# A change to a kernel

A Trainium2 kernel in raw Bass. Each change is traced through the code before it is run; then its result is given, and at the end why.

## The inputs

From the reference program:

~~~python
D_MODEL = 1024
BATCH = 1
SEQ = 128
DEPTH = 1
DEC_BATCH = 1
DEC_SEQ = 256
PAST_LEN = 128
GRID_W = 64
D_SSM = 512
SSM_GROUP = 16
N_SSM_GROUPS = D_SSM // SSM_GROUP
SSM_STATE = 64
N_DIR = 2
D_GMLP = D_MODEL - D_SSM
GMLP_HEADS = 4
GMLP_HEAD_DIM = D_GMLP // GMLP_HEADS
CHUNK = 128
D_MIX = D_SSM + D_GMLP
D_IN = D_SSM + 2 * D_GMLP
N_EXPERTS = 16
N_EXPERT_GROUPS = 4
EXPERTS_PER_GROUP = N_EXPERTS // N_EXPERT_GROUPS
TOP_K = 2
D_EXPERT = 512
N_MOD = 6
EPS = 1e-6
DT_MIN = 1e-3
DT_MAX = 1e-1
kernel_name = "hybrid_s5_gmlp_grouped_moe_diffusion_step"
~~~

The reference program's inputs, by name, type and shape:

~~~text
x_prompt: float32 [1, 128, 1024]
x_sample: float32 [1, 256, 1024]
c: float32 [1, 1024]
state_ssm_re: float32 [1, 1, 2, 32, 64]
state_ssm_im: float32 [1, 1, 2, 32, 64]
c_ctx: float32 [1024]
norm1_w: float32 [1, 1024]
norm2_w: float32 [1, 1024]
w_mod: float32 [1, 1024, 6144]
b_mod: float32 [1, 6144]
w_in: float32 [1, 1024, 1536]
ssm_a_re: float32 [1, 2, 32, 64]
ssm_a_im: float32 [1, 2, 32, 64]
ssm_log_dt: float32 [1, 2, 32]
ssm_b_re: float32 [1, 2, 32, 64, 16]
ssm_b_im: float32 [1, 2, 32, 64, 16]
ssm_c_re: float32 [1, 2, 32, 16, 64]
ssm_c_im: float32 [1, 2, 32, 16, 64]
ssm_d: float32 [1, 512]
w_glu: float32 [1, 512, 512]
gmlp_ln_w: float32 [1, 512]
gmlp_ln_b: float32 [1, 512]
gmlp_w_s: float32 [1, 4, 128, 128]
gmlp_b_s: float32 [1, 4, 128]
w_out: float32 [1, 1024, 1024]
router_w: float32 [1024, 16]
router_b: float32 [16]
w_gate: float32 [1, 16, 1024, 512]
w_up: float32 [1, 16, 1024, 512]
w_down: float32 [1, 16, 512, 1024]
final_norm_w: float32 [1024]
~~~

## The kernel

This version passes the check below. Parts that the changes do not touch are left out, as marked.

~~~python
from contextlib import ExitStack
import concourse.bass as bass
from concourse import mybir
F32 = mybir.dt.float32
I32 = mybir.dt.int32
U32 = mybir.dt.uint32
ALU = mybir.AluOpType
ACT = mybir.ActivationFunctionType
AX = mybir.AxisListType
P = 128
D = 1024
KD = D // P
DS = 512
NT = 3
CH = 4
NC = 97
TOK = NC * CH
T0 = [0, 132, 260]
GP = 16
Q = 2 * GP
ROWS = 98
LAT = 33
HEADS = 4
NE = 16
DE = 512
PAIRS = 2 * NT * P
SORTED = PAIRS + P
UNIT = 4096
EPS = 1e-6
PI = 3.141592653589793
BIG = 1.0e30
class Steps:
    def __init__(self, eng, sem):
        self.eng, self.sem, self.n = eng, sem, 0
    def __call__(self, ins):
        ins.then_inc(self.sem, 1)
        self.n += 1
        return self.n
    def settle(self, n=None):
        self.eng.wait_ge(self.sem, self.n if n is None else n)
def build(nc, io):
    ctx = ExitStack()
    with ctx:
        sems = {}
        def S(name):
            if name not in sems:
                sems[name] = ctx.enter_context(nc.semaphore(name))
            return sems[name]
        arena = ctx.enter_context(nc.sbuf_tensor("arena", [P, 9 * UNIT + 16128], F32))
        n_i = ctx.enter_context(nc.sbuf_tensor("n_i", [P, NE], I32))
        off_i = ctx.enter_context(nc.sbuf_tensor("off_i", [P, NE], I32))
        pos_u = ctx.enter_context(nc.sbuf_tensor("pos_u", [P, 8], U32))
        wts = ctx.enter_context(nc.sbuf_tensor("wts", [P, 8], F32))
        psum = ctx.enter_context(nc.psum_tensor("psum", [P, 8, 512], F32))
        bank = [psum[:, i, :] for i in range(8)]
        def view(off, *dims):
            n = 1
            for x in dims:
                n *= x
            v = arena[:, off:off + n]
            if len(dims) == 2:
                v = v.rearrange("p (a b) -> p a b", a=dims[0])
            if len(dims) == 3:
                v = v.rearrange("p (a b c) -> p a b c", a=dims[0], b=dims[1])
            if len(dims) == 4:
                v = v.rearrange("p (a b c d) -> p a b c d", a=dims[0], b=dims[1], c=dims[2])
            return v
        def slot(s):
            return s * UNIT
        F = 9 * UNIT
        X = view(F, NT, D)
        h1T = view(F + 3072, KD, TOK)
        yT = h1T
        U = view(F + 6176, GP, NC)
        L = view(F + 7728, GP, P)
# ... lines 76 to 80 left out
        BT = view(slot(7), 2, Q, 16)
        Bb = view(slot(7) + 1024, 2, Q, 16)
        Cbd = view(slot(8) + 2048, 2, Q, 32)
        CA = view(slot(3), 2, Q, P)
        BB = [view(slot(5), Q, P), view(slot(2), Q, P)]
        rawB = arena[0:64, slot(6):slot(6) + 2048]
        rawC = arena[0:64, F + 7728:F + 7728 + 2048]
        CT = view(F + 9776, 2, Q, 16)
        prod1 = view(F + 10800, Q, 16)
        prod2 = view(F + 11312, Q, 16)
        Bt = view(slot(7), 2, Q, P)
        V = view(slot(5), 2 * ROWS, 32)
        prm = slot(6) + 2176
        lnw = view(prm, DS)
        lnb = view(prm + 512, DS)
        bsr = view(prm + 1024, HEADS, P)
        wsraw = view(slot(2), HEADS, P)
        wsT = view(slot(2) + 512, HEADS, P)
        wout = [view(slot(7), KD, 512), view(slot(8), KD, 512)]
        g1rows = view(F + 6176, 2, D)
        abrows = view(F + 9776, 2, 2, D)
        modrows = arena[0:96, F + 8736:F + 8864]
        g2rows = view(F + 10240, 2, D)
        h2 = view(slot(6), NT, D)
        h2T = view(F + 3072, KD, NT * P)
        hsr = view(slot(7), 6, D)
        hTs = view(F + 3072, KD, SORTED)
        ystage = view(F + 12288, D)
        actT = view(F + 13312, 4, P)
        sg = view(F + 13824, 2, P)
        picked = view(slot(3), NT, 2, D)
        fnw = view(slot(5), D)
        cur = [F + 14928]
        def small(*dims):
            n = 1
            for x in dims:
                n *= x
            v = view(cur[0], *dims)
            cur[0] += n
            assert cur[0] <= F + 16128
            return v
        ident = small(P)
        vecT = small(P)
        sil = small(KD, 2)
        modT = small(6, 2, KD)
        aff1 = small(2, KD)
        Tre = small(2, 2, GP)
        Tim = small(2, 2, GP)
        dt1, dt2 = small(2, 2, GP), small(2, 2, GP)
        pt1, pt2 = small(2, 2, GP), small(2, 2, GP)
        st = small(32)
        fin = small(2, Q)
        epsc = small(1)
        bnst, bnag = small(6), small(6)
        pc = [prm]
        def temp(*dims):
            n = 1
            for x in dims:
                n *= x
            v = view(pc[0], *dims)
            pc[0] += n
            assert pc[0] <= slot(7)
            return v
# ... lines 144 to 157 left out
        hsd = nc.dram_tensor("sorted_tokens", (SORTED, D), F32, kind="Internal").ap()
        modd = nc.dram_tensor("modulation_rows", (6, 2, D), F32, kind="Internal").ap()
        ysd = nc.dram_tensor("sorted_outputs", (SORTED, D), F32, kind="Internal").ap()
# ... lines 161 to 165 left out
        wd = io["w_down"][0].rearrange("e (k p) n -> p e k n", p=P)
        def mod_half(m, h):
            return ("mod", 2 * m + h, w_mod[:, :, m * D + h * 512:m * D + h * 512 + 512])
        def in_part(n):
            return ("in", n, w_in[:, :, n * 512:n * 512 + 512])
        units = [mod_half(0, 0), mod_half(0, 1), mod_half(1, 0), mod_half(1, 1), in_part(0), in_part(1), in_part(2)] \
            + [mod_half(m, h) for m in range(2, 6) for h in range(2)]
        RING = 2
        GROUPS = 3
        EROUNDS = NE // GROUPS
        def chunk_dst(t, b):
            return U[32 * t:32 * t + 32, b:GP:4, :]
        def chunk_src(t, b):
            return psum[32 * b:32 * b + 32, 0:4, 0:TOK].rearrange("p c (j t) -> p t c j", t=CH)[:, t, :, :]
        def eunits(g):
            return view(slot(3 * g), KD, 512), view(slot(3 * g + 1), KD, 512), view(slot(3 * g + 2), 4, D)
        router_w = view(slot(6) + 3840, KD, NE)
        rbrow = view(slot(6) + 3968, NE)
        rc = [slot(6) + 3072]
        def rtemp(*dims):
            n = 1
            for x in dims:
                n *= x
            v = view(rc[0], *dims)
            rc[0] += n
            assert rc[0] <= slot(6) + 3840
            return v
# ... lines 193 to 201 left out
        FAM = "abc"
        block = ctx.enter_context(nc.Block())
        @block.sync
        def _(sp):
            def prologue_unit(i):
                if i >= RING:
                    sp.wait_ge(S("unit_used"), i - RING + 1)
                sp.dma_start(view(slot(i % RING), KD, 512), units[i][2]).then_inc(S(f"unit_in{i % RING}"), 16)
            sp.wait_ge(S("vec_in"), 5 * 16)
            prologue_unit(0)
# ... lines 212 to 223 left out
            sp.dma_start(wglu, io["w_glu"][0].rearrange("(k p) n -> p k n", p=P)).then_inc(S("wglu_in"), 16)
            sp.dma_start(lnw, io["gmlp_ln_w"][0].partition_broadcast(P)).then_inc(S("ln_in"), 16)
            sp.dma_start(lnb, io["gmlp_ln_b"][0].partition_broadcast(P)).then_inc(S("ln_in"), 16)
            sp.dma_start(bsr, io["gmlp_b_s"][0].partition_broadcast(P)).then_inc(S("ln_in"), 16)
            sp.wait_ge(S("bt_ready"), 16)
            sp.dma_start(wsraw, io["gmlp_w_s"][0].rearrange("h p q -> p h q")).then_inc(S("ws_in"), 16)
# ... lines 230 to 236 left out
            def load(g, e):
                for name, dst, w in zip(("gate", "up", "down"), eunits(g), (wg, wu, wd)):
                    if not isinstance(e, int) or e >= GROUPS:
                        for f in FAM:
                            if name == "gate":
                                sp.wait_ge(S(f"act_done_{f}"), (e - (GROUPS - 1)) * 4)
                            if name == "down":
                                sp.wait_ge(S(f"evac_v_{f}"), (e - (GROUPS - 1)) + 1)
                    src = w[:, e, :, :] if isinstance(e, int) else \
                        w[:, bass.ds(e, 1), :, :].rearrange("p o k n -> p (o k) n")
                    sp.dma_start(dst, src).then_inc(S(f"{name}_in{g}"), 16)
            sp.wait_ge(S("mod_rows_out"), 1)
            sp.dma_start(modd.rearrange("m s (k p) -> (m s k) p", p=P), modrows).then_inc(S("modd_in"), 16)
            sp.wait_ge(S("modd_in"), 16)
            sp.wait_ge(S("y_ready"), 4)
            sp.dma_start(g1rows.rearrange("p a b -> p (a b)"),
                         modd[2].rearrange("s d -> (s d)").partition_broadcast(P)).then_inc(S("g1_in"), 16)
            sp.wait_ge(S("states_copied"), 1)
            load(1, 1)
            sp.wait_ge(S("yt_done"), 4)
            for i, m in enumerate((4, 3)):
                sp.dma_start(abrows[:, i].rearrange("p a b -> p (a b)"),
                             modd[m].rearrange("s d -> (s d)").partition_broadcast(P)).then_inc(S("ab_in"), 16)
            sp.wait_ge(S("unit_used"), 15)
            load(0, 0)
            for t in range(6):
                if t == 0:
                    sp.wait_ge(S("tok_sent"), 16 * 7)
                sp.dma_start(hsr[:, t, :], hsd[t * P:(t + 1) * P, :]).then_inc(S(f"hs_in{t}"), 16)
            sp.wait_ge(S("hs_ready"), 12)
            sp.dma_start(g2rows.rearrange("p a b -> p (a b)"),
                         modd[5].rearrange("s d -> (s d)").partition_broadcast(P)).then_inc(S("g2_in"), 16)
            sp.wait_ge(S("routed"), 1)
            load(2, 2)
            with sp.Fori(1, EROUNDS) as r:
                for g in range(GROUPS):
                    load(g, r * GROUPS + g)
            load(0, NE - 1)
            for f in FAM:
                sp.wait_ge(S(f"evac_v_{f}"), NE - 2 + 1)
            sp.dma_start(fnw, io["final_norm_w"].partition_broadcast(P)).then_inc(S("fnw_in"), 16)
            sp.wait_ge(S("states_copied"), 1)
            for ri, name in enumerate(("out_re", "out_im")):
# ... lines 280 to 287 left out
        def _(pe):
            mm, tr = nc.tensor.matmul, nc.tensor.transpose
            pe.wait_ge(S("ident_ready"), 1)
            pe.wait_ge(S("vec_in"), 5 * 16)
            pe.wait_ge(S("d_in"), 4 * 16)
            tr(bank[7][:, 0:96], vrows[0:96, :], ident[0:96, 0:96]).then_inc(S("vec_ready"), 1)
            pe.wait_ge(S("a_in"), 4 * 16)
            tr(bank[6][:, 0:P], arow[:, :], ident[:, :])
            pe.wait_ge(S("adt_done"), 1)
            tr(bank[6][:, P:P + 64], adrow[0:64, :], ident[0:64, 0:64]).then_inc(S("acol_ready"), 1)
            def unit_wait(i):
                pe.wait_ge(S(f"unit_in{i % RING}"), 16 * (i // RING + 1))
                return view(slot(i % RING), KD, 512)
            def modulation(i, b):
                w = unit_wait(i)
                m, half = divmod(units[i][1], 2)
                for kk in range(4):
                    o = bank[b][:, 16 * m:16 * m + 16].rearrange("p (s k) -> p k s", s=2)[:, 4 * half + kk, :]
                    for k in range(KD):
                        last = mm(o, w[:, k, kk * P:(kk + 1) * P], sil[:, k, :], start=(k == 0), stop=(k == KD - 1))
                return last
            pe.wait_ge(S("sil_ready"), 1)
            for i in range(2):
                modulation(i, 5).then_inc(S("unit_used"), 1)
            pe.wait_ge(S("b_in"), 32)
            for h in range(16):
                last = tr(bank[h // 8][:, (h % 8) * 64:(h % 8) * 64 + 64],
                          rawB.rearrange("q (n h) -> q h n", h=16)[:, h, :], ident[0:64, 0:64])
            last.then_inc(S("bt_raw_ready"), 1)
            modulation(2, 5).then_inc(S("unit_used"), 1)
            pe.wait_ge(S("c_in"), 64)
            for h in range(16):
                last = tr(bank[2 + h // 8][:, (h % 8) * 64:(h % 8) * 64 + 64],
                          rawC[:, h * P:(h + 1) * P], ident[0:64, 0:64])
            last.then_inc(S("ct_raw_ready"), 1)
            modulation(3, 5).then_inc(S("unit_used"), 1)
            pe.wait_ge(S("xn_done"), 3)
            for k in range(KD):
                if k == 1:
                    pe.wait_ge(S("mod_a_copied"), 1)
                if k >= 2:
                    pe.wait_ge(S("h1_done"), k - 1)
                for t in range(NT):
                    last = tr(bank[4 + k % 2][:, T0[t]:T0[t] + P], xn[:, t, k * P:(k + 1) * P], ident[:, :])
                last.then_inc(S("xt_ready"), 1)
            def z_columns(w, c, out):
                for k in range(KD):
                    last = mm(out, w[:, k, c * P:(c + 1) * P], h1T[:, k, :], start=(k == 0), stop=(k == KD - 1))
                return last
            pe.wait_ge(S("h1_done"), KD)
            pe.wait_ge(S("gap_done"), 1)
            w = unit_wait(4)
            for c in range(4):
                pe.wait_ge(S("raw_copied"), 2)
                last = z_columns(w, c, bank[c][:, 0:TOK])
            last.then_inc(S("unit_used"), 1)
            pe.wait_ge(S("bb_done"), 1)
            pe.wait_ge(S("small_copied"), 2)
            for q in range(Q):
                out = bank[6 + q // 16][:, (q % 16) * 32:(q % 16) * 32 + 32]
# ... lines 348 to 360 left out
            for n in range(16):
                if n >= 4:
                    pe.wait_ge(S("v_copied"), n - 3)
                for ri in range(2):
                    for j in range(2):
# ... lines 366 to 370 left out
            for c in range(4):
                if c >= 2:
                    pe.wait_ge(S("ug_done"), c - 1)
                last = z_columns(w, c, bank[4 + c % 2][:, 0:TOK])
                last.then_inc(S("zu_ready") if c < 3 else S("unit_used"), 1)
            w = unit_wait(6)
            pe.wait_ge(S("lk_copied"), 1)
            for t in range(NT):
                b = (7, 4, 5)[t]
                if t > 0:
                    pe.wait_ge(S("ug_done"), t + 2)
                for k in range(KD):
                    last = mm(bank[b][:, :], h1T[:, k, T0[t]:T0[t] + P], w[:, k, :],
                              start=(k == 0), stop=(k == KD - 1))
                last.then_inc(S("zv_ready") if t < 2 else S("unit_used"), 1)
            pe.wait_ge(S("ws_in"), 16)
            pe.wait_ge(S("vg_done"), 2)
            for h in range(HEADS):
                last = tr(bank[4][:, h * P:(h + 1) * P], wsraw[:, h, :], ident[:, :])
            last.then_inc(S("ws_ready"), 1)
            pe.wait_ge(S("ws_copied"), 1)
            pe.wait_ge(S("vg_done"), 3)
            for t in range(NT):
                pe.wait_ge(S("vn_done"), t + 1)
                b = (7, 5, 6)[t]
                for h in range(HEADS):
                    last = mm(bank[b][:, h * P:(h + 1) * P], vn[:, t, h * P:(h + 1) * P], wsT[:, h, :],
                              start=True, stop=True)
                last.then_inc(S("spatial_ready"), 1)
            pe.wait_ge(S("lat_states"), 1)
            pe.wait_ge(S("ctx_states"), 1)
            pe.wait_ge(S("v_copied"), 16)
            for b in range(4):
                for c in range(4):
                    gp = 4 * c + b
                    out = bank[b][:, c * NC:(c + 1) * NC]
                    mm(out, L[:, gp, :], U[:, gp, :], start=True, stop=False)
                    for d in range(2):
                        for ri in range(2):
                            last = mm(out, CA[:, ri, d * GP + gp, :],
                                      V[:, d * ROWS + d:d * ROWS + d + NC, ri * GP + gp],
                                      start=False, stop=(d == 1 and ri == 1))
                last.then_inc(S("y_ready"), 1)
            pe.wait_ge(S("fin_done"), 1)
            tr(bank[4][0:64, 0:P], fin.rearrange("p a b -> p (a b)"), ident[:, :]).then_inc(S("states_ready"), 1)
            pe.wait_ge(S("yg_done"), 3)
            for i in range(7, 11):
                modulation(i, 5).then_inc(S("unit_used"), 1)
            pe.wait_ge(S("wglu_in"), 16)
            pe.wait_ge(S("g_done"), 16)
            for c in range(4):
                for k in range(4):
                    last = mm(bank[c][:, 0:TOK], wglu[:, k, c * P:(c + 1) * P], gT[:, k, :],
                              start=(k == 0), stop=(k == 3))
                last.then_inc(S("glu_ready"), 1)
            for i in range(11, 15):
                modulation(i, 5).then_inc(S("unit_used"), 1)
            pe.wait_ge(S("mod_b_done"), 1)
            tr(bank[7][0:96, 0:P], modT.rearrange("p m s k -> p (m s k)"), ident[:, :]).then_inc(S("mod_rows_ready"), 1)
            pe.wait_ge(S("yt_done"), 4)
            pe.wait_ge(S("wout_in"), 32)
            for n in range(6):
                if n == 0:
                    pe.wait_ge(S("yg_done"), 3)
                    pe.wait_ge(S("states_copied"), 1)
                    pe.wait_ge(S("mod_rows_out"), 1)
                if n >= 4:
                    pe.wait_ge(S("x1_done"), n - 3)
                t, h = divmod(n, 2)
                for k in range(KD):
                    last = mm(bank[4 + n % 4][:, :], yT[:, k, T0[t]:T0[t] + P], wout[h][:, k, :],
                              start=(k == 0), stop=(k == KD - 1))
                last.then_inc(S("wo_ready"), 1)
            for n in range(6):
                t, h = divmod(n, 2)
                pe.wait_ge(S("h2_done"), t + 1)
                if n >= 4:
                    pe.wait_ge(S("h2t_copied"), n - 3)
                for kk in range(4):
                    k = 4 * h + kk
                    last = tr(bank[n % 4][:, kk * P:(kk + 1) * P], h2[:, t, k * P:(k + 1) * P], ident[:, :])
# ... lines 452 to 482 left out
            def one_pass(f, e, g, width, start):
                wgt, wup, wdn = eunits(g)
                for j in range(4):
                    for c, w in ((0, wgt), (P, wup)):
                        for k in range(KD):
                            last = mm(bank[j][:, c:c + width], w[:, k, j * P:(j + 1) * P],
                                      hTs[:, k, bass.ds(start, width)], start=(k == 0), stop=(k == KD - 1))
                    last.then_inc(S(f"gu_ready_{f}"), 1)
            def down(f, e, g, width):
                wdn = eunits(g)[2]
                for h in range(2):
                    for j in range(4):
                        last = mm(bank[4 + h][0:width, :], actT[:, j, 0:width], wdn[:, j, h * 512:h * 512 + 512],
                                  start=(j == 0), stop=(j == 3))
                    last.then_inc(S(f"down_ready_{f}"), 1)
# ... lines 498 to 531 left out
        def _(act):
            A = nc.scalar.activation
# ... lines 534 to 545 left out
            act.wait_ge(S("phase_done"), 1)
            A(tp[5][:, :], adcol[:, 0, :], ACT.Exp).then_inc(S("trig_done"), 1)
            A(sincos_out, sincos_in, ACT.Sin).then_inc(S("trig_done"), 1)
            act.wait_ge(S("small_copied"), 1)
            A(sil.rearrange("p k s -> p s k"), vecT[:, 0:16].rearrange("p (s k) -> p s k", s=2),
              ACT.Silu).then_inc(S("sil_ready"), 1)
            act.wait_ge(S("x_in"), 48)
            for t in range(NT):
                n = a(A(xn[:, t, :], X[:, t, :], ACT.Square, accum_out=st[:, t:t + 1]))
            a.settle()
            A(st[:, 3:6], st[:, 0:3], ACT.Sqrt, bias=epsc[:, 0:1], scale=1.0 / D).then_inc(S("root_done"), 1)
            act.wait_ge(S("rstd_done"), 1)
            for t in range(NT):
                A(xn[:, t, :], X[:, t, :], ACT.Copy, scale=st[:, 6 + t:7 + t]).then_inc(S("xn_done"), 1)
            act.wait_ge(S("aff1_done"), 1)
            for k in range(KD):
                act.wait_ge(S("xt_ready"), k + 1)
                b = bank[4 + k % 2]
                A(h1T[:, k, 0:P], b[:, 0:P], ACT.Identity, bias=modT[:, 0, 0, k:k + 1], scale=aff1[:, 0, k:k + 1])
                A(h1T[:, k, T0[1]:TOK], b[:, T0[1]:TOK], ACT.Identity, bias=modT[:, 0, 1, k:k + 1],
                  scale=aff1[:, 1, k:k + 1]).then_inc(S("h1_done"), 1)
            act.wait_ge(S("unit_used"), 5)
            for b in range(2):
                for t in range(CH):
                    last = A(chunk_dst(t, b), chunk_src(t, b), ACT.Copy)
            last.then_inc(S("u_done_a"), 1)
            act.wait_ge(S("lk_ready"), 1)
# ... lines 573 to 579 left out
            for n in range(16):
                act.wait_ge(S("v_ready"), n + 1)
                dr, g0 = (2 * n) // GP, (2 * n) % GP
                for ri in range(2):
                    last = A(Vr[:, dr, ri, g0:g0 + 2, 1 - dr:1 - dr + NC],
                             bank[n % 4][:, 2 * ri * NC:2 * ri * NC + 2 * NC].rearrange("p (g j) -> p g j", g=2),
                             ACT.Copy)
                last.then_inc(S("v_copied"), 1)
            for c in range(4):
                act.wait_ge(S("zu_ready") if c < 3 else S("unit_used"), c + 1 if c < 3 else 6)
                A(ugT[:, c, :], bank[4 + c % 2][:, 0:TOK], ACT.Gelu_apprx_tanh).then_inc(S("ug_done"), 1)
            for t in range(NT):
                act.wait_ge(S("zv_ready") if t < 2 else S("unit_used"), t + 1 if t < 2 else 7)
                A(vn[:, t, :], bank[(7, 4, 5)[t]][:, :], ACT.Gelu_apprx_tanh).then_inc(S("vg_done"), 1)
            act.wait_ge(S("ln_var"), 1)
            A(st[:, 16:19], st[:, 12:15], ACT.Sqrt, bias=epsc[:, 0:1]).then_inc(S("ln_root"), 1)
            act.wait_ge(S("spatial_ready"), 3)
            for b in range(4):
                act.wait_ge(S("y_ready"), b + 1)
                for t in range(CH):
                    A(gT[32 * b:32 * b + 32, :, :].rearrange("p c (j t) -> p t c j", t=CH)[:, t, :, :],
                      bank[b][32 * t:32 * t + 32, 0:4 * NC].rearrange("p (c j) -> p c j", c=4),
# ... lines 602 to 611 left out
            for n in range(6):
                act.wait_ge(S("h2t_ready"), n + 1)
                t, h = divmod(n, 2)
                A(h2T[:, 4 * h:4 * h + 4, t * P:(t + 1) * P], bank[n % 4][:, :].rearrange("p (a b) -> p a b", a=4),
                  ACT.Copy).then_inc(S("h2t_copied"), 1)
            act.wait_ge(S("logits_ready"), 1)
            A(r1.rearrange("p a b -> p (a b)"), bank[4][:, 0:NT * NE], ACT.Exp, scale=-1.0).then_inc(S("exp_done"), 1)
            for n in range(0, 12, 2):
                act.wait_ge(S("hs_ready"), n + 1)
                t, h = divmod(n, 2)
                A(hTs[:, 4 * h:4 * h + 4, t * P:(t + 1) * P], bank[n % 4][:, :].rearrange("p (a b) -> p a b", a=4),
                  ACT.Copy).then_inc(S("hs_copied_a"), 1)
            act.wait_ge(S("int_done"), 1)
            act.wait_ge(S("tok_sent"), 16 * 7)
# ... lines 626 to 628 left out
            def one_pass(f, e, i, start):
# ... lines 630 to 638 left out
                else:
                    act.wait_ge(S("written_a" if f == "b" else "written_b"), (e + 2) * 16)
                A(ystage[:, 0:512], bank[4][:, :], ACT.Copy).then_inc(S(f"evac_a_{f}"), 1)
                act.wait_ge(S(f"evac_a_{f}"), e + 2)
                act.wait_ge(S(f"evac_v_{f}"), e + 2)
                act.dma_start(ysd[bass.ds(start + P * i, P), :], ystage[:, :]).then_inc(S(f"written_{f}"), 16)
            def expert(e):
                start = act.value_load(off_i[0:1, bass.ds(e, 1)], min_val=0, max_val=PAIRS)
                one_pass("a", e, 0, start)
                for i, f in enumerate("bc", 1):
                    n = act.value_load(n_i[0:1, bass.ds(e, 1)], min_val=0, max_val=NT * P)
                    with act.If(n > P * i):
                        start = act.value_load(off_i[0:1, bass.ds(e, 1)], min_val=0, max_val=PAIRS - P * i)
                        one_pass(f, e, i, start)
                    with act.Else():
                        act.sem_inc(S(f"silu_done_{f}"), 4)
                        act.sem_inc(S(f"evac_a_{f}"), 1)
                        act.sem_inc(S(f"written_{f}"), 16)
# ... lines 657 to 665 left out
        def _(dve):
            V_ = nc.vector
            d = Steps(dve, S("dve_own"))
            def v(ins):
                d(ins)
                d.settle()
# ... lines 672 to 675 left out
            tt(adrow[0:64, :].rearrange("q (t n) -> q t n", t=2), arow[0:64, :].rearrange("q (t n) -> q t n", t=2),
               dtr[0:64, 0:2].unsqueeze(2).broadcast_to([64, 2, 64]), ALU.mult).then_inc(S("adt_done"), 1)
            dve.wait_ge(S("vec_ready"), 1)
            cp(vecT[:, 0:96], bank[7][:, 0:96]).then_inc(S("small_copied"), 1)
            dve.wait_ge(S("acol_ready"), 1)
            d(cp(acol.rearrange("p a b -> p (a b)"), bank[6][:, 0:P]))
            d(cp(s0c.rearrange("p a b -> p (a b)"), bank[6][:, 64:P]))
            v(cp(adcol.rearrange("p a b -> p (a b)"), bank[6][:, P:P + 64]))
            dve.sem_inc(S("small_copied"), 1)
# ... lines 685 to 695 left out
            dve.wait_ge(S("root_done"), 1)
            V_.reciprocal(st[:, 6:9], st[:, 3:6]).then_inc(S("rstd_done"), 1)
            dve.wait_ge(S("trig_done"), 2)
            d(V_.memset(pw[:, 0, 0, :], 1.0))
# ... lines 700 to 702 left out
            def cmul(o, x, y):
                d(tt(tp[0][:, :], x[:, 0, :], y[:, 0, :], ALU.mult))
                d(tt(tp[1][:, :], x[:, 1, :], y[:, 1, :], ALU.mult))
                d(tt(tp[2][:, :], x[:, 0, :], y[:, 1, :], ALU.mult))
                v(tt(tp[3][:, :], x[:, 1, :], y[:, 0, :], ALU.mult))
                d(tt(o[:, 0, :], tp[0][:, :], tp[1][:, :], ALU.subtract))
                v(tt(o[:, 1, :], tp[2][:, :], tp[3][:, :], ALU.add))
# ... lines 710 to 735 left out
            def over_h(x, n=16):
                return x.unsqueeze(2).broadcast_to([P, Q, n])
            def halves(o, in0, in1, op):
                for g in range(2):
                    part = slice(64 * g, 64 * g + 64)
                    d(tt(o[part, :, 16 * g:16 * g + 16], in0[part], in1[part], op))
# ... lines 742 to 751 left out
            for t in range(CH):
                if t == 1:
                    dve.wait_ge(S("ct_raw_ready"), 1)
                    for i in range(2):
                        cp(CT.rearrange("p r q h -> p h (r q)")[:, 8 * i:8 * i + 8, :],
                             bank[2 + i][:, :].rearrange("p (h q) -> p h q", h=8)).then_inc(S("raw_copied"), 1)
                    dve.wait_ge(S("raw_copied"), 2)
                if t == 2:
                    dve.wait_ge(S("unit_used"), 4)
                    v(tt(modT[:, 0:2], bank[5][:, 0:32].rearrange("p (m s k) -> p m s k", m=2, s=2),
                         vecT[:, 32:48].rearrange("p (m k) -> p m k", m=2).unsqueeze(2).broadcast_to([P, 2, 2, KD]),
                         ALU.add))
                    dve.sem_inc(S("mod_a_copied"), 1)
                    stt(aff1, modT[:, 1], 1.0, vecT[:, 16:24].unsqueeze(1).broadcast_to([P, 2, KD]),
                        ALU.add, ALU.mult).then_inc(S("aff1_done"), 1)
                for o, x, y, op in ((0, 0, 1, ALU.subtract), (1, 1, 0, ALU.add)):
# ... lines 768 to 788 left out
            dve.sem_inc(S("params_done"), 1)
            dve.wait_ge(S("unit_used"), 5)
            for b in range(2, 4):
                for t in range(CH):
# ... lines 793 to 805 left out
            for gp in range(GP):
                d(stt(L[:, gp, :], ident[:, :], vecT[:, 80 + gp:81 + gp], L[:, gp, :], ALU.mult, ALU.add))
            dve.wait_ge(S("v_copied"), 16)
            d.settle()
            d(V_.memset(V[:, 0, :], 0.0))
# ... lines 811 to 813 left out
            def row_pair(f, b):
                return V[:, f:b + 1:b - f, :].rearrange("p d (i g) -> p d i g", i=2)
# ... lines 816 to 832 left out
            bv = bnag[:, 0:6].rearrange("p (t m) -> p m t", m=2)
            cp(st[:, 12:15], bv[:, 1, :]).then_inc(S("ln_var"), 1)
            dve.wait_ge(S("ln_root"), 1)
            v(V_.reciprocal(st[:, 20:23], st[:, 16:19]))
            for t in range(NT):
# ... lines 838 to 841 left out
            dve.wait_ge(S("ws_ready"), 1)
            cp(wsT.rearrange("p a b -> p (a b)"), bank[4][:, :]).then_inc(S("ws_copied"), 1)
            for t in range(NT):
                dve.wait_ge(S("spatial_ready"), t + 1)
                o = yT[:, 4:8, T0[t]:T0[t] + P]
                v(tt(o, bank[(7, 5, 6)[t]][:, :].rearrange("p (a b) -> p a b", a=4), bsr, ALU.add))
                tt(o, o, ugT[:, :, T0[t]:T0[t] + P], ALU.mult).then_inc(S("yg_done"), 1)
            dve.wait_ge(S("ctx_states"), 1)
            d(cp(fin[:, :, 0:GP], V[:, LAT - 1, :].rearrange("p (i g) -> p i g", i=2)))
            cp(fin[:, :, GP:Q], V[:, ROWS, :].rearrange("p (i g) -> p i g", i=2)).then_inc(S("fin_done"), 1)
            dve.wait_ge(S("states_ready"), 1)
            cp(statesT[0:64, :], bank[4][0:64, 0:P]).then_inc(S("states_copied"), 1)
            for c in range(4):
                dve.wait_ge(S("sgm_done"), c + 1)
                tt(yT[:, c, :], gT[:, c, :], sgm[:, c, :], ALU.mult).then_inc(S("yt_done"), 1)
            dve.wait_ge(S("unit_used"), 15)
            for q in range(2):
                v(tt(modT[:, 2:6].rearrange("p m s k -> p s m k")[:, q], bank[5][:, 32:96].rearrange(
                    "p (m s k) -> p s m k", m=4, s=2)[:, q], vecT[:, 48:80].rearrange("p (m k) -> p m k", m=4), ALU.add))
            stt(modT[:, 4], modT[:, 4], 1.0, vecT[:, 24:32].unsqueeze(1).broadcast_to([P, 2, KD]),
                ALU.add, ALU.mult).then_inc(S("mod_b_done"), 1)
            dve.wait_ge(S("mod_rows_ready"), 1)
            cp(modrows, bank[7][0:96, 0:P]).then_inc(S("mod_rows_out"), 1)
            dve.wait_ge(S("g1_in"), 16)
            for n in range(6):
                t, h = divmod(n, 2)
                c = slice(h * 512, h * 512 + 512)
                dve.wait_ge(S("wo_ready"), n + 1)
                v(tt(xtmp[:, :], bank[4 + n % 4][:, :], g1rows[:, min(t, 1), c], ALU.mult))
                tt(X[:, t, c], X[:, t, c], xtmp[:, :], ALU.add).then_inc(S("x1_done"), 1)
                if n < 5:
                    dve.wait_ge(S("x1_done"), n + 1)
            dve.wait_ge(S("ab_in"), 32)
            for t in range(NT):
                dve.wait_ge(S("root2_done"), t + 1)
                v(V_.reciprocal(st[:, 6 + t:7 + t], st[:, 3 + t:4 + t]))
                v(stt(h2[:, t, :], X[:, t, :], st[:, 6 + t:7 + t], abrows[:, 0, min(t, 1), :], ALU.mult, ALU.mult))
                tt(h2[:, t, :], h2[:, t, :], abrows[:, 1, min(t, 1), :], ALU.add).then_inc(S("h2_done"), 1)
            flat = "p a b -> p (a b)"
            row16 = desc[:, :].unsqueeze(1).broadcast_to([P, NT, NE])
            row4 = desc[:, 12:16].unsqueeze(1).broadcast_to([P, NT, 4])
            dve.wait_ge(S("exp_done"), 1)
            dve.wait_ge(S("tri_done"), 1)
            v(ts(r1.rearrange(flat), r1.rearrange(flat), 1.0, None, ALU.add))
            v(V_.reciprocal(sig.rearrange(flat), r1.rearrange(flat)))
            v(tt(sel, sig, rbrow[:, :].unsqueeze(1).broadcast_to([P, NT, NE]), ALU.add))
            quad = sel.rearrange("p t (g e) -> p e t g", e=4)
            d(tt(g1, quad[:, 0], quad[:, 1], ALU.max))
# ... lines 890 to 897 left out
            def first_max(o, x, n, prio, scratch):
                v(V_.tensor_reduce(q1[:, 0:NT], x, AX.X, ALU.max))
                v(tt(scratch, x, q1[:, 0:NT].unsqueeze(2).broadcast_to([P, NT, n]), ALU.is_equal))
                v(tt(scratch, scratch, prio, ALU.mult))
                v(V_.tensor_reduce(q1[:, 0:NT], scratch, AX.X, ALU.max))
                v(tt(o, scratch, q1[:, 0:NT].unsqueeze(2).broadcast_to([P, NT, n]), ALU.is_equal))
# ... lines 904 to 941 left out
            def one_pass(f, e):
                for j in range(4):
                    dve.wait_ge(S(f"silu_done_{f}"), e * 4 + j + 1)
                    tt(actT[:, j, :], sg[:, j % 2, :], bank[j][:, P:2 * P], ALU.mult).then_inc(S(f"act_done_{f}"), 1)
                dve.wait_ge(S(f"down_ready_{f}"), e * 2 + 2)
                if f == "a":
                    for x in FAM:
                        dve.wait_ge(S(f"written_{x}"), (e + 1) * 16)
                else:
                    dve.wait_ge(S("written_a" if f == "b" else "written_b"), (e + 2) * 16)
                cp(ystage[:, 512:D], bank[5][:, :]).then_inc(S(f"evac_v_{f}"), 1)
            def expert(e):
                one_pass("a", e)
                for i, f in enumerate("bc"):
                    n = dve.value_load(n_i[0:1, bass.ds(e, 1)], min_val=0, max_val=NT * P)
                    with dve.If(n > P * (i + 1)):
                        one_pass(f, e)
                    with dve.Else():
                        dve.sem_inc(S(f"act_done_{f}"), 4)
                        dve.sem_inc(S(f"evac_v_{f}"), 1)
# ... lines 962 to 978 left out
        def _(pool):
            G = nc.gpsimd
            p = Steps(pool, S("pool_own"))
            def w(ins):
                p(ins)
                p.settle()
# ... lines 985 to 1002 left out
            G.memset(h1T[:, :, P:T0[1]], 0.0).then_inc(S("gap_done"), 1)
            pool.wait_ge(S("x_in"), 48)
            pool.wait_ge(S("v_init"), 1)
            for s in range(32):
                f, b = s, ROWS + LAT - 1 - s
# ... lines 1008 to 1016 left out
            last.then_inc(S("ctx_states"), 1)
            pool.wait_ge(S("yg_done"), 3)
            pool.dma_start(router_w, io["router_w"].rearrange("(k p) n -> p k n", p=P)).then_inc(S("rw_in"), 16)
            pool.dma_start(rbrow, io["router_b"].partition_broadcast(P)).then_inc(S("rw_in"), 16)
            p(G.memset(ones[:, :], 1.0))
            w(G.memset(tri[:, :], 1.0))
            p(G.affine_select(out=tri[:, :], in_=tri[:, :], compare_op=ALU.is_gt, fill=0.0, base=0,
                              pattern=[[1, P]], channel_multiplier=-1))
            w(G.iota(desc_i, [[-1, NE]], base=NE, channel_multiplier=0))
            G.tensor_copy(desc[:, :], desc_i).then_inc(S("tri_done"), 1)
            pool.wait_ge(S("rw_in"), 32)
            pool.wait_ge(S("routed"), 1)
            for k in range(2):
                for t in range(NT):
                    pool.indirect_dma_start(
                        out=hsd, out_offset=bass.IndirectOffsetOnAxis(ap=pos_u[:, 3 * k + t:3 * k + t + 1], axis=0),
                        in_=h2[:, t, :], in_offset=None).then_inc(S("tok_sent"), 16)
            pool.dma_start(ysd[PAIRS:SORTED, :], h2[:, 0, :]).then_inc(S("tok_sent"), 16)
            G.memset(hTs[:, :, PAIRS:SORTED], 0.0).then_inc(S("pad_done"), 1)
            for f in FAM:
                pool.wait_ge(S(f"written_{f}"), 16 * (NE + 1))
            for t in range(NT):
                for k in range(2):
                    pool.indirect_dma_start(
                        out=picked[:, t, k, :], out_offset=None, in_=ysd,
                        in_offset=bass.IndirectOffsetOnAxis(ap=pos_u[:, 3 * k + t:3 * k + t + 1], axis=0)
                    ).then_inc(S(f"picked_in{t}"), 16)
IN_NAMES = ["x_prompt", "x_sample", "c", "state_ssm_re", "state_ssm_im", "c_ctx", "norm1_w", "norm2_w", "w_mod",
# ... lines 1045 to 1047 left out
OUTS = [("out_p", (1, 128, 1024)), ("out_s", (1, 256, 1024)), ("out_re", (1, 1, 2, 32, 64)),
        ("out_im", (1, 1, 2, 32, 64))]
def kernel(**inputs):
# ... lines 1051 to 1054 left out
    arrays, io = {}, {}
    for name in IN_NAMES:
        a = np.ascontiguousarray(inputs[name])
        arrays[f"in_{name}"] = a
        io[name] = nc.dram_tensor(f"in_{name}", a.shape, mybir.dt.from_np(a.dtype), kind="ExternalInput").ap()
    for name, shape in OUTS:
        io[name] = nc.dram_tensor(name, shape, F32, kind="ExternalOutput").ap()
# ... lines 1062 to 1065 left out
~~~

## The check

Each version is built for the chip and then run in the instruction-level simulator with its race detector on. The run must end, and the outputs must be finite and agree with the reference within bounds. A version can fail by a data race, a semaphore race, a deadlock, NaN or inf, wrong values, a read of memory that it has not written, or a refusal by the build. The simulator fills memory that was never written with NaN and refuses most reads of bytes that still belong to an earlier tile.

## Change 1, to the kernel above

~~~diff
--- before.py
+++ after.py
@@ -99,7 +99,9 @@
         wout = [view(slot(7), KD, 512), view(slot(8), KD, 512)]
         g1rows = view(F + 6176, 2, D)
         abrows = view(F + 9776, 2, 2, D)
-        modrows = arena[0:96, F + 8736:F + 8864]
+        mrow1 = arena[0:2, slot(8):slot(8) + 2048]
+        n2rows = view(F + 13872, D)
+        mrow = arena[0:2, slot(2) + 1024:slot(2) + 4096]
         g2rows = view(F + 10240, 2, D)
         h2 = view(slot(6), NT, D)
         h2T = view(F + 3072, KD, NT * P)
@@ -122,7 +124,7 @@
         ident = small(P)
         vecT = small(P)
         sil = small(KD, 2)
-        modT = small(6, 2, KD)
+        modT = small(2, 2, KD)
         aff1 = small(2, KD)
         Tre = small(2, 2, GP)
         Tim = small(2, 2, GP)
@@ -169,8 +171,9 @@
         def in_part(n):
             return ("in", n, w_in[:, :, n * 512:n * 512 + 512])
         units = [mod_half(0, 0), mod_half(0, 1), mod_half(1, 0), mod_half(1, 1), in_part(0), in_part(1), in_part(2)] \
-            + [mod_half(m, h) for m in range(2, 6) for h in range(2)]
+            + [mod_half(m, h) for m in (2, 4, 3, 5) for h in range(2)]
         RING = 2
+        NPRE = 13
         GROUPS = 3
         EROUNDS = NE // GROUPS
         def chunk_dst(t, b):
@@ -245,16 +248,16 @@
                     src = w[:, e, :, :] if isinstance(e, int) else \
                         w[:, bass.ds(e, 1), :, :].rearrange("p o k n -> p (o k) n")
                     sp.dma_start(dst, src).then_inc(S(f"{name}_in{g}"), 16)
-            sp.wait_ge(S("mod_rows_out"), 1)
-            sp.dma_start(modd.rearrange("m s (k p) -> (m s k) p", p=P), modrows).then_inc(S("modd_in"), 16)
-            sp.wait_ge(S("modd_in"), 16)
             sp.wait_ge(S("y_ready"), 4)
+            sp.wait_ge(S("modd_in2"), 16)
             sp.dma_start(g1rows.rearrange("p a b -> p (a b)"),
                          modd[2].rearrange("s d -> (s d)").partition_broadcast(P)).then_inc(S("g1_in"), 16)
             sp.wait_ge(S("states_copied"), 1)
             load(1, 1)
             sp.wait_ge(S("yt_done"), 4)
+            sp.dma_start(n2rows, io["norm2_w"][0].partition_broadcast(P)).then_inc(S("n2_in"), 16)
             for i, m in enumerate((4, 3)):
+                sp.wait_ge(S(f"modd_in{m}"), 16)
                 sp.dma_start(abrows[:, i].rearrange("p a b -> p (a b)"),
                              modd[m].rearrange("s d -> (s d)").partition_broadcast(P)).then_inc(S("ab_in"), 16)
             sp.wait_ge(S("unit_used"), 15)
@@ -264,6 +267,7 @@
                     sp.wait_ge(S("tok_sent"), 16 * 7)
                 sp.dma_start(hsr[:, t, :], hsd[t * P:(t + 1) * P, :]).then_inc(S(f"hs_in{t}"), 16)
             sp.wait_ge(S("hs_ready"), 12)
+            sp.wait_ge(S("modd_in5"), 16)
             sp.dma_start(g2rows.rearrange("p a b -> p (a b)"),
                          modd[5].rearrange("s d -> (s d)").partition_broadcast(P)).then_inc(S("g2_in"), 16)
             sp.wait_ge(S("routed"), 1)
@@ -298,29 +302,40 @@
             def unit_wait(i):
                 pe.wait_ge(S(f"unit_in{i % RING}"), 16 * (i // RING + 1))
                 return view(slot(i % RING), KD, 512)
-            def modulation(i, b):
+            def modulation(i, b, bias):
                 w = unit_wait(i)
-                m, half = divmod(units[i][1], 2)
-                for kk in range(4):
-                    o = bank[b][:, 16 * m:16 * m + 16].rearrange("p (s k) -> p k s", s=2)[:, 4 * half + kk, :]
-                    for k in range(KD):
-                        last = mm(o, w[:, k, kk * P:(kk + 1) * P], sil[:, k, :], start=(k == 0), stop=(k == KD - 1))
+                out = bank[b][0:2, :]
+                for k in range(KD):
+                    last = mm(out, sil[:, k, :], w[:, k, :], start=(k == 0), stop=(k == KD - 1 and not bias))
+                if bias:
+                    last.then_inc(S("unit_used"), 1)
+                    for kk in range(4):
+                        c = 32 + 4 * units[i][1] + kk
+                        last = mm(out[:, kk * P:(kk + 1) * P], vecT[:, c:c + 1].broadcast_to([P, 2]), ident[:, :],
+                                  start=False, stop=(kk == 3))
                 return last
             pe.wait_ge(S("sil_ready"), 1)
-            for i in range(2):
-                modulation(i, 5).then_inc(S("unit_used"), 1)
+            pe.wait_ge(S("small_copied"), 1)
+            modulation(0, 4, False).then_inc(S("unit_used"), 1)
+            modulation(1, 7, False).then_inc(S("unit_used"), 1)
             pe.wait_ge(S("b_in"), 32)
             for h in range(16):
                 last = tr(bank[h // 8][:, (h % 8) * 64:(h % 8) * 64 + 64],
                           rawB.rearrange("q (n h) -> q h n", h=16)[:, h, :], ident[0:64, 0:64])
             last.then_inc(S("bt_raw_ready"), 1)
-            modulation(2, 5).then_inc(S("unit_used"), 1)
+            pe.wait_ge(S("mrow_done"), 1)
+            modulation(2, 4, False).then_inc(S("unit_used"), 1)
             pe.wait_ge(S("c_in"), 64)
             for h in range(16):
                 last = tr(bank[2 + h // 8][:, (h % 8) * 64:(h % 8) * 64 + 64],
                           rawC[:, h * P:(h + 1) * P], ident[0:64, 0:64])
             last.then_inc(S("ct_raw_ready"), 1)
-            modulation(3, 5).then_inc(S("unit_used"), 1)
+            pe.wait_ge(S("mrow_done"), 2)
+            modulation(3, 7, False).then_inc(S("unit_used"), 1)
+            pe.wait_ge(S("mrow_done"), 4)
+            for i in range(16):
+                last = tr(bank[5][:, 2 * i:2 * i + 2], mrow1[0:2, i * P:(i + 1) * P], ident[0:2, 0:2])
+            last.then_inc(S("mod_a_ready"), 1)
             pe.wait_ge(S("xn_done"), 3)
             for k in range(KD):
                 if k == 1:
@@ -383,6 +398,11 @@
                     last = mm(bank[b][:, :], h1T[:, k, T0[t]:T0[t] + P], w[:, k, :],
                               start=(k == 0), stop=(k == KD - 1))
                 last.then_inc(S("zv_ready") if t < 2 else S("unit_used"), 1)
+            pe.wait_ge(S("v_copied"), 16)
+            for i in range(7, NPRE):
+                if i >= 9:
+                    pe.wait_ge(S("mrow_done"), i - 4)
+                modulation(i, (i + 1) % 2, True).then_inc(S("mrow_ready"), 1)
             pe.wait_ge(S("ws_in"), 16)
             pe.wait_ge(S("vg_done"), 2)
             for h in range(HEADS):
@@ -397,9 +417,12 @@
                     last = mm(bank[b][:, h * P:(h + 1) * P], vn[:, t, h * P:(h + 1) * P], wsT[:, h, :],
                               start=True, stop=True)
                 last.then_inc(S("spatial_ready"), 1)
+            for i in range(NPRE, 15):
+                pe.wait_ge(S("mrow_done"), i - 4)
+                modulation(i, (i + 1) % 2, True).then_inc(S("mrow_ready"), 1)
+            pe.wait_ge(S("mrow_done"), 12)
             pe.wait_ge(S("lat_states"), 1)
             pe.wait_ge(S("ctx_states"), 1)
-            pe.wait_ge(S("v_copied"), 16)
             for b in range(4):
                 for c in range(4):
                     gp = 4 * c + b
@@ -413,9 +436,6 @@
                 last.then_inc(S("y_ready"), 1)
             pe.wait_ge(S("fin_done"), 1)
             tr(bank[4][0:64, 0:P], fin.rearrange("p a b -> p (a b)"), ident[:, :]).then_inc(S("states_ready"), 1)
-            pe.wait_ge(S("yg_done"), 3)
-            for i in range(7, 11):
-                modulation(i, 5).then_inc(S("unit_used"), 1)
             pe.wait_ge(S("wglu_in"), 16)
             pe.wait_ge(S("g_done"), 16)
             for c in range(4):
@@ -423,17 +443,12 @@
                     last = mm(bank[c][:, 0:TOK], wglu[:, k, c * P:(c + 1) * P], gT[:, k, :],
                               start=(k == 0), stop=(k == 3))
                 last.then_inc(S("glu_ready"), 1)
-            for i in range(11, 15):
-                modulation(i, 5).then_inc(S("unit_used"), 1)
-            pe.wait_ge(S("mod_b_done"), 1)
-            tr(bank[7][0:96, 0:P], modT.rearrange("p m s k -> p (m s k)"), ident[:, :]).then_inc(S("mod_rows_ready"), 1)
             pe.wait_ge(S("yt_done"), 4)
             pe.wait_ge(S("wout_in"), 32)
             for n in range(6):
                 if n == 0:
                     pe.wait_ge(S("yg_done"), 3)
                     pe.wait_ge(S("states_copied"), 1)
-                    pe.wait_ge(S("mod_rows_out"), 1)
                 if n >= 4:
                     pe.wait_ge(S("x1_done"), n - 3)
                 t, h = divmod(n, 2)
@@ -549,6 +564,9 @@
             act.wait_ge(S("small_copied"), 1)
             A(sil.rearrange("p k s -> p s k"), vecT[:, 0:16].rearrange("p (s k) -> p s k", s=2),
               ACT.Silu).then_inc(S("sil_ready"), 1)
+            def first_rows(i):
+                act.wait_ge(S("unit_used"), i + 1)
+                A(mrow1[:, i * 512:(i + 1) * 512], bank[(4, 7)[i % 2]][0:2, :], ACT.Copy).then_inc(S("mrow_done"), 1)
             act.wait_ge(S("x_in"), 48)
             for t in range(NT):
                 n = a(A(xn[:, t, :], X[:, t, :], ACT.Square, accum_out=st[:, t:t + 1]))
@@ -557,6 +575,8 @@
             act.wait_ge(S("rstd_done"), 1)
             for t in range(NT):
                 A(xn[:, t, :], X[:, t, :], ACT.Copy, scale=st[:, 6 + t:7 + t]).then_inc(S("xn_done"), 1)
+            for i in range(4):
+                first_rows(i)
             act.wait_ge(S("aff1_done"), 1)
             for k in range(KD):
                 act.wait_ge(S("xt_ready"), k + 1)
@@ -591,8 +611,21 @@
             for t in range(NT):
                 act.wait_ge(S("zv_ready") if t < 2 else S("unit_used"), t + 1 if t < 2 else 7)
                 A(vn[:, t, :], bank[(7, 4, 5)[t]][:, :], ACT.Gelu_apprx_tanh).then_inc(S("vg_done"), 1)
-            act.wait_ge(S("ln_var"), 1)
-            A(st[:, 16:19], st[:, 12:15], ACT.Sqrt, bias=epsc[:, 0:1]).then_inc(S("ln_root"), 1)
+            def ln_root():
+                act.wait_ge(S("ln_var"), 1)
+                A(st[:, 16:19], st[:, 12:15], ACT.Sqrt, bias=epsc[:, 0:1]).then_inc(S("ln_root"), 1)
+            for i in range(8):
+                m = (2, 4, 3, 5)[i // 2]
+                c = (i // 2) % 3 * D + (i % 2) * 512
+                if i == 6:
+                    act.wait_ge(S("modd_in2"), 16)
+                if i == NPRE - 7:
+                    ln_root()
+                act.wait_ge(S("mrow_ready"), i + 1)
+                A(mrow[:, c:c + 512], bank[i % 2][0:2, :], ACT.Copy).then_inc(S("mrow_done"), 1)
+                if i % 2 == 1:
+                    act.wait_ge(S("mrow_done"), i + 5)
+                    act.dma_start(modd[m], mrow[:, c - 512:c + 512]).then_inc(S(f"modd_in{m}"), 16)
             act.wait_ge(S("spatial_ready"), 3)
             for b in range(4):
                 act.wait_ge(S("y_ready"), b + 1)
@@ -757,8 +790,8 @@
                              bank[2 + i][:, :].rearrange("p (h q) -> p h q", h=8)).then_inc(S("raw_copied"), 1)
                     dve.wait_ge(S("raw_copied"), 2)
                 if t == 2:
-                    dve.wait_ge(S("unit_used"), 4)
-                    v(tt(modT[:, 0:2], bank[5][:, 0:32].rearrange("p (m s k) -> p m s k", m=2, s=2),
+                    dve.wait_ge(S("mod_a_ready"), 1)
+                    v(tt(modT, bank[5][:, 0:32].rearrange("p (m k s) -> p m s k", m=2, s=2),
                          vecT[:, 32:48].rearrange("p (m k) -> p m k", m=2).unsqueeze(2).broadcast_to([P, 2, 2, KD]),
                          ALU.add))
                     dve.sem_inc(S("mod_a_copied"), 1)
@@ -854,14 +887,6 @@
             for c in range(4):
                 dve.wait_ge(S("sgm_done"), c + 1)
                 tt(yT[:, c, :], gT[:, c, :], sgm[:, c, :], ALU.mult).then_inc(S("yt_done"), 1)
-            dve.wait_ge(S("unit_used"), 15)
-            for q in range(2):
-                v(tt(modT[:, 2:6].rearrange("p m s k -> p s m k")[:, q], bank[5][:, 32:96].rearrange(
-                    "p (m s k) -> p s m k", m=4, s=2)[:, q], vecT[:, 48:80].rearrange("p (m k) -> p m k", m=4), ALU.add))
-            stt(modT[:, 4], modT[:, 4], 1.0, vecT[:, 24:32].unsqueeze(1).broadcast_to([P, 2, KD]),
-                ALU.add, ALU.mult).then_inc(S("mod_b_done"), 1)
-            dve.wait_ge(S("mod_rows_ready"), 1)
-            cp(modrows, bank[7][0:96, 0:P]).then_inc(S("mod_rows_out"), 1)
             dve.wait_ge(S("g1_in"), 16)
             for n in range(6):
                 t, h = divmod(n, 2)
@@ -872,6 +897,7 @@
                 if n < 5:
                     dve.wait_ge(S("x1_done"), n + 1)
             dve.wait_ge(S("ab_in"), 32)
+            dve.wait_ge(S("a2_done"), 1)
             for t in range(NT):
                 dve.wait_ge(S("root2_done"), t + 1)
                 v(V_.reciprocal(st[:, 6 + t:7 + t], st[:, 3 + t:4 + t]))
@@ -1025,6 +1051,11 @@
             w(G.iota(desc_i, [[-1, NE]], base=NE, channel_multiplier=0))
             G.tensor_copy(desc[:, :], desc_i).then_inc(S("tri_done"), 1)
             pool.wait_ge(S("rw_in"), 32)
+            pool.wait_ge(S("n2_in"), 16)
+            pool.wait_ge(S("ab_in"), 32)
+            w(G.tensor_scalar(abrows[:, 0], abrows[:, 0], 1.0, None, ALU.add))
+            G.tensor_tensor(abrows[:, 0], abrows[:, 0], n2rows[:, :].unsqueeze(1).broadcast_to([P, 2, D]),
+                            ALU.mult).then_inc(S("a2_done"), 1)
             pool.wait_ge(S("routed"), 1)
             for k in range(2):
                 for t in range(NT):
~~~

### Trace

1. Inventory, in diff order.
 - Views: `modrows` goes. `mrow1` is partitions 0–1 of slot 8, columns 0–2047. `n2rows` is F+13872..14896. `mrow` is partitions 0–1 of slot 2, columns 1024–4095.
 - `modT` shrinks to (2,2,KD). Units 7–14 are reordered to m = 2, 4, 3, 5, and `NPRE = 13`.
 - SP: the `modrows` store goes. Waits on `modd_in2`, `modd_in4`, `modd_in3` and `modd_in5` come in, plus the `n2rows` load (`n2_in`).
 - PE: `modulation` gives row output [2,512] with optional bias matmuls. Units 0–3 use banks 4/7, then 16 transposes go into bank 5 (`mod_a_ready`). Units 7–12 follow the zv matmuls, and 13–14 follow the spatial matmuls, in banks 0/1 (`mrow_ready`, `mrow_done`). The old late modulation and its transpose go.
 - ACT: `first_rows`, `ln_root`, eight row copies and four DMAs to `modd`.
 - DVE: `modT` reads a new layout, the modT[2:6] block goes, and an `a2_done` wait is added.
 - Pool: two operations on `abrows[:, 0]`, then `a2_done`.

2. Is the row matmul right? `mm(out, sil[:, k, :], w[:, k, :])` has a 128x2 stationary operand and a 128x512 moving operand. The output is 2x512 fp32, one full bank. The bias term `vecT[:, c:c + 1].broadcast_to([P, 2])` against `ident` gives vecT[j] in both rows. The column is 32+4*(2m+h)+kk, the old 32+8m+k. It uses `start=False` on columns whose written bits the first matmul set, so it adds. The stop flag on the last slice only has no hardware effect, per the Trainium skill's PSUM page. Arithmetic holds.

3. Do the first four units line up? `first_rows(i)` reads bank 4,7,4,7 after `unit_used` i+1. PE rewrites bank 4 after `mrow_done` 1 and bank 7 after 2. Bank 7 also held the vector transpose, and PE waits `small_copied` 1 before using it. Transpose i = 8m+k writes columns 2i, 2i+1, which matches `(m k s)`. Its input `mrow1` is complete at `mrow_done` 4. The k=0 transpose into bank 4 comes after that wait, and the k=1 one into bank 5 after `mod_a_copied`. Closed.

4. Could the early part lock up? ACT runs `first_rows` after xn, which needs `rstd_done`. DVE posts that before its printed `ct_raw_ready` wait. PE posts `bt_raw_ready` before waiting `mrow_done` 1, and DVE's `mod_a_ready` wait at t == 2 needs no later DVE work. No cycle appears in the printed lines.

5. Late units. Unit 7 uses bank (7+1)%2 = 0, and ACT trip 0 reads bank 0. Unit 9 reuses bank 0 after `mrow_done` 5, which is trip 0's value. Unit 12 waits 8, which is trip 3. Unit 13 waits 9, trip 4; unit 14 waits 10, trip 5. The last copy makes 12, and PE waits 12 before the y matmuls write banks 0 and 1. Before unit 7, `v_copied` 16 frees both banks.
 ACT reaches `ln_root` at trip 6, after unit 12's copy. That lets DVE form vn, and PE then finishes spatial and issues unit 13. This closes as a chain without a loop. Where SP issues units 7–14 (lines 230–236) is left out.

6. Row copies into `mrow`. Trips 0,1 (m=2) fill columns 0–1023, trips 2,3 (m=4) fill 1024–2047, and trips 4,5 (m=3) fill 2048–3071. Trips 6,7 (m=5) have (i//2)%3 = 0 and fill 0–1023 again. Trip 6 first runs `act.wait_ge(S("modd_in2"), 16)`, which frees those bytes. Each DMA waits `mrow_done` i+5: trip 1 gives 6, trip 7 gives 12. The data is therefore written before each store starts.

7. When are the `mrow` bytes released to the next owner? `eunits(0)` has `view(slot(2), 4, D)`, all 4096 columns of slot 2 on all partitions. `load(0, 0)` writes it as "down", and with integer e = 0 < GROUPS it waits for nothing of its own. The last reader of `mrow` is `act.dma_start(modd[m], mrow[:, c - 512:c + 512])` at trip 7. It reads partitions 0–1 of slot 2, columns 1024–2047, and posts `modd_in5`.

8. Does anything before `load(0, 0)` cover that read? SP's waits in order are `y_ready` 4, `modd_in2`, `states_copied`, `yt_done` 4, `modd_in4`, `modd_in3` and `unit_used` 15. The `modd_in5` wait comes only after `hs_ready` 12, below `load(0, 0)`.
 Could `yt_done` imply it? It depends on ACT computing after it issued the DMA, which shows issue and not completion. `modd_in3` belongs to an earlier DMA and says nothing of a later one. The DMA page of the Trainium skill gives the completion semaphore as the ordering a kernel author has: once the full count has arrived, the data has landed. The name `modd_in5` is new, so no unchanged left-out line waits on it. The read of `mrow` and the down-weight write are unordered, on different queues.

9. Do the other three stores have cover? `modd_in2`, `modd_in4` and `modd_in3` are all waited by SP above `load(0, 0)`. Only m=5 is exposed. Its DRAM read into `g2rows` is ordered by `modd_in5`, so that side is sound.

10. Pool part: `abrows[:, 0]` receives mod4 with its bias. Pool adds 1 after `ab_in` 32, settles, and multiplies by `n2rows` after `n2_in`. DVE waits `a2_done` before its reads, so the old (mod+1)*norm2 is kept. `n2rows` overlaps `sg` (F+13824..14080), but ACT waits `tok_sent` 16*7, posted by Pool DMAs issued after waiting `routed`, itself after h2 used `a2_done`. `n2rows` ends at F+14896, below the small area at F+14928.

11. `mrow` against earlier slot 2 users: `BB[1]` is read by PE before `mrow_ready`, and `wsraw`/`wsT` stop at column 1024. `mrow1` is followed by `Bt`, whose writing lines are left out, as are the views at 76–80. Nothing printed contradicts those placements.

12. Weighing: counts, banks and values come out consistent, and no deadlock shows in the printed lines. The one fault is the `modd[5]` store reading `mrow` in slot 2 while SP's first down-weight load may overwrite it. It has no ordering on any schedule, though in time the store would usually be long finished. The forecast is that the race detector reports a data race on SBUF there. The remaining doubt is whether the detector flags pairs widely separated in time.

Verdict before the run: it fails with a data race (chance of passing: 17 in 100).

### Result

The version failed with a data race.

~~~text
RaceCondition: Single-core race (core 0)
WRITE(arena) without proper synchronization with prior op READ(arena) that updates modd_in5 to 16, but this WRITE only waited on modd_in5 >= 0. Both are SDMA packets (numbered per (queue, engine) ring, over the whole run, in the order their producers registered them): prior is packets on HWDGE queue of Activation (qActDynamicHW) engines 0,1 (#11 on engine 0); current is packets on HWDGE queue of SP (qSPDynamicHW) engines 0,1,2,3,4,5,6,7,8,9,10,11,12,13,14,15 (#37 on engine 0): different DMA queues, and nothing but a waited semaphore orders packets across queues. Remedy: wait the earlier DMA's  [cut]
Prior Instruction I-3535 : ACT DMACopy wait:S[mrow_done]>=12 out=[dt.float32@modulation_rows_set+10240:[[1024, 2], [1, 1024]]] in=[dt.float32@arena_set+9216:[[52992, 2], [1, 1024]]] queue=qActDynamicHW mode=Copy oob_is_err=True cce_op=AluOpType.bypass single_packet=False ant_dge_precooked=True  update:S[modd_in5]+=16
Current Instruction I-113 :  SP DMACopy out=[dt.float32@arena_set+8192:[[52992, 128], [1024, 4], [1, 1024]]] in=[dt.float32@in_w_down_set:[[1024, 128], [131072, 4], [1, 1024]]] queue=qSPDynamicHW mode=Copy oob_is_err=True cce_op=AluOpType.bypass single_packet=False ant_dge_precooked=True  update:S[down_in0]+=16
~~~

## Trying a fix

Step 8 found it. I-3535 is the trip 7 store of `mrow`, reading arena columns 9216 to 10239; I-113 is the "down" load of `load(0, 0)`, covering 8192 to 12287. SP has seen only `modd_in5 >= 0`. The existing wait for 16 must move above that load.

~~~diff
--- before.py
+++ after.py
@@ -262,4 +262,5 @@
                              modd[m].rearrange("s d -> (s d)").partition_broadcast(P)).then_inc(S("ab_in"), 16)
             sp.wait_ge(S("unit_used"), 15)
+            sp.wait_ge(S("modd_in5"), 16)
             load(0, 0)
             for t in range(6):
@@ -268,5 +269,4 @@
                 sp.dma_start(hsr[:, t, :], hsd[t * P:(t + 1) * P, :]).then_inc(S(f"hs_in{t}"), 16)
             sp.wait_ge(S("hs_ready"), 12)
-            sp.wait_ge(S("modd_in5"), 16)
             sp.dma_start(g2rows.rearrange("p a b -> p (a b)"),
                          modd[5].rearrange("s d -> (s d)").partition_broadcast(P)).then_inc(S("g2_in"), 16)
~~~

The full count of `modd_in5` now precedes the write into slot 2, and SP program order still places it before the `g2rows` load. No cycle follows: ACT issues the m = 5 store after `mrow_ready` 8 and before the y copies, while SP already needs `yt_done` 4 here. Later loads into slot 2 inherit the order. The remaining risk is a second fault in left-out lines, such as the users of `n2rows` or `mrow1` space, so a pass is likely. Chance of passing: 87 in 100.

The patched version passed the check.

The run confirms that waiting for `modd_in5` 16 before `load(0, 0)` closes the reported pair and shows no second fault; the patched version was not run on a chip. The patch cures the fault. It also holds back the gate and up loads, which write slots 0 and 1 and need no such wait, so their freedom to overlap the store is given up. A wait before the down load of that one call alone, inside `load`, would keep that freedom; it was not run.

## Why change 1 failed

The rule that decides is on the DMA page of the Trainium skill: DMAs on different queues are ordered only by a waited completion semaphore, so neither the issue of a store nor the end of an earlier one shows that its read is over.

By the same page a chip has no order either. A delayed store could send weight bytes to `modd[5]`, though it has likely finished by then (not run).

In the passing kernel slot 2 held no modulation rows; `modrows` lay at F + 8736 and its store was waited through `modd_in`.

The trace in hindsight. Steps 7 and 8 decided it, and they hold; so do the bank and wait values of step 5, recounted. The result settles the doubt of step 12 for this pair: the detector flagged it for want of a waited semaphore. How far apart in time the two DMAs ran is not shown. Step 11 on `BB[1]` and `Bt`, and step 5 on SP's issue of units 7–14, rested on left-out lines; the patched version differs from the failing one only in the moved wait, so in the simulator those placements and the lock-up checks of steps 4 and 5 held.

To carry over. When a change stages rows for a DMA store inside a buffer that another queue later refills, check that the completion of every store that still reads those bytes is waited for, directly or through another engine that waited for it, before the refill, not only before the reader of the stored data.
